# A change to a kernel

A Trainium2 kernel in raw Bass. Each change is traced through the code before it is run; then its result is given, and at the end why.

## The inputs

From the reference program:

~~~python
D_MODEL = 1024
BATCH = 1
SEQ = 256
DEPTH = 1
HEAD_DIM = 64
MOBA_HEADS = 8
MOBA_WIDTH = MOBA_HEADS * HEAD_DIM
MOBA_BLOCK = 256
MOBA_TOPK = 3
MOBA_Q_CHUNK = 16
DIFF_HEADS = 4
DIFF_QK_DIM = HEAD_DIM
DIFF_V_DIM = 2 * HEAD_DIM
DIFF_WIDTH = DIFF_HEADS * DIFF_V_DIM
MIX_WIDTH = MOBA_WIDTH + DIFF_WIDTH
IN_SPLITS = (MOBA_WIDTH, MOBA_WIDTH, MOBA_WIDTH,
             DIFF_HEADS * 2 * DIFF_QK_DIM, DIFF_HEADS * 2 * DIFF_QK_DIM, DIFF_WIDTH)
IN_COLS = sum(IN_SPLITS)
ATTN_Q_BLOCK = 128
ROPE_THETA = 10000.0
EPS = 1e-6
NEG_INF = -1e30
PEER_HEADS = 8
PEER_NKEYS = 128
PEER_EXPERTS = PEER_NKEYS * PEER_NKEYS
PEER_DK = 256
PEER_HALF = PEER_DK // 2
PEER_TOPK = 16
PEER_TOK_CHUNK = 128
MEM_LEN = 256
N_BRANCH = 3
MIX_W = D_MODEL // 2
CONV_K = 3
SB_HEADS = 8
SB_HEAD_DIM = MIX_W // SB_HEADS
SB_BLOCK = 128
RET_HEADS = 4
RET_HEAD_DIM = MIX_W // RET_HEADS
RET_CHUNK = 128
XA_HEADS = 4
XA_HEAD_DIM = D_MODEL // XA_HEADS
D_FF = 4 * D_MODEL
ROPE_BASE = 10000.0
def setup_inputs(seed=0):
    out = dict(first_inputs(seed))
    for name, value in second_inputs(seed + 1).items():
        if name != "x":
            out[name + "_2"] = value
    return out
def setup_inputs(seed=0):
    import zlib
    import numpy as np
    out = dict(_drawn_inputs(seed))
    spreads = {}
    factors = {'attn_norm': 3.49,
     'q_norm_moba': 6.968,
     'k_norm_moba': 8.0,
     'q_norm_diff': 8.0,
     'k_norm_diff': 8.0,
     'lambda_k1': 183.936,
     'lambda_q2': 7.039,
     'lambda_k2': 8.0,
     'moba_out_gain': 7.491,
     'diff_out_gain': 8.0,
     'ffn_norm': 8.0,
     'norm_mix_g_2': 3.257,
     'b_gate_2': 8.0,
     'conv_b_2': 7.764,
     'ret_norm_g_2': 8.0,
     'norm_xa_g_2': 8.0,
     'norm_mem_g_2': 8.0,
     'norm_mlp_g_2': 16.607,
     'final_g_2': 21.632,
     'lambda_q1': 64.0}
    for name, (base, spread) in spreads.items():
        noise = np.random.default_rng([zlib.crc32(name.encode()), seed]).standard_normal(out[name].shape)
        drawn = base * np.exp(spread * noise) if base else spread * noise
        out[name] = __import__('jax').numpy.asarray(drawn.astype(out[name].dtype))
    for name, factor in factors.items():
        out[name] = (out[name] * factor).astype(out[name].dtype)
    return out
~~~

## The kernel

This version passes the check below. Parts that the changes do not touch are left out, as marked.

~~~python
from contextlib import ExitStack
import numpy as np
import concourse.bass as bass
from concourse import mybir
F32 = mybir.dt.float32
F32R = mybir.dt.float32r
U32 = mybir.dt.uint32
ALU = mybir.AluOpType
ACT = mybir.ActivationFunctionType
AX = mybir.AxisListType.X
P = 128
D = 1024
KT = D // P
T = 256
TT = T // P
# ... lines 16 to 21 left out
SC = 384
# ... lines 23 to 29 left out
CHUNK_AT = [16 * (h - AHEAD_HEADS) + at for h in range(AHEAD_HEADS, PEER_H) for at in (3, 7)]
SUB_AT = {16 * (h - AHEAD_HEADS) + 11: h for h in range(AHEAD_HEADS, PEER_H)}
CHUNK_AT += [CHUNK_AT[-1] + 9 + 4 * i for i in range(12)]
HI_AT = {at - 10: i for i, at in enumerate(CHUNK_AT) if at >= 10}
LOW_AT = {max(at - 2, 8): i for i, at in enumerate(CHUNK_AT)}
# ... lines 35 to 37 left out
MIX_AT = [MIX_TURNED + 12 + 2 * i for i in range(4)]
DIAGS = 8
# ... lines 40 to 48 left out
STREAM = [("w_in", 24), ("xk", 4), ("w_out", 8), ("query", 16), ("xv0", 4), ("xv1", 4), ("xk_late", 4),
          ("in_nat", 20), ("in_sqk", 8), ("in_conv", 12), ("in_gate", 24), ("branch", 12), ("w_o", 8),
          ("xq", 8), ("xo", 8), ("mlp_up", 32), ("mlp_down", 32)]
FIRST = {}
N_CHUNKS = 0
for _name, _n in STREAM:
    FIRST[_name] = N_CHUNKS
# ... lines 56 to 77 left out
MOVED = ("w_in", "w_out", "xv0", "xv1", "in_nat", "w_o", "xo", "mlp_down")
BEFORE = {"ffn": "w_out", "mix": "xk_late", "xa": "w_o", "mlp": "xo", "final": "mlp_down"}
HALVES = {"mix": [(0, 0), (1, 0), (0, 1), (1, 1)]}
for _name in ("ffn", "xa", "mlp", "final"):
    HALVES[_name] = [(0, 0), (0, 1), (1, 0), (1, 1)]
NORMS = ["attn", "mem", "ffn", "mix", "xa", "mlp", "final"]
UNSCALED = ("attn", "ffn", "xa", "mlp")
# ... lines 85 to 87 left out
def keys_done(step):
    return sum(n for at, n in KEY_PIECES.items() if at < step)
def plan():
    order = []
    def add(key, chunk=None):
        order.append((key, chunk))
    def norm(name):
        for g in range(4):
            add((name, "hT", g))
# ... lines 97 to 101 left out
    def transposed(name, n, first):
        for c in range(n):
            add((name, c), first + 2 * c + 1)
    norm("attn")
# ... lines 106 to 108 left out
    for step in range(12 + 4):
# ... lines 110 to 112 left out
        if step in KEY_PIECES:
            add(None, FIRST["xk"] + keys_done(step + 1) // KT - 1)
# ... lines 115 to 120 left out
        if step == 1:
            norm("mem")
# ... lines 123 to 136 left out
    norm("ffn")
# ... lines 138 to 143 left out
        for key, chunk in values(n):
# ... lines 145 to 187 left out
    norm("xa")
    transposed("xq", 4, FIRST["xq"])
    for h in range(4):
        add(("xs", h))
    for h in range(5):
        if h < 4:
            add(("xpT", h))
        if h > 0:
# ... lines 196 to 202 stand in the diff
        if key is None:
            last = chunk
            continue
        last = chunk if chunk is not None else last
        results += chunk is None and key[0] != "y"
        if key[0] == "y":
            bank = 4 + 2 * key[1] + key[2]
        else:
            among = key[0] in ("query", "sub", "xv", "xk_late") or key in (("mixh", 0, 0), ("mixh", 0, 1), ("in_nat", 0, 0))
            first = key[0] == "w_in" or key[:2] == ("attn", "hT")
# ... lines 213 to 245 left out
def split_order():
    keys = []
    for name in ("attn", "mem", "mixT", "ffn", "mix", "reT", "sbT", "xa", "xo_h", "mlp"):
        if name == "mix":
            keys += [("mixh", t, q) for t in range(TT) for q in range(2)]
        elif name in NORMS:
            keys += [(name, "hT", g) for g in range(4)]
# ... lines 253 to 255 left out
def build(nc, x_in, mem_in, stream, sub_keys, experts, ffn_rows, c1_in, c2_in, c3_in, fg_in, out):
    at = plan()
    with ExitStack() as ctx:
        sems = {}
        def S(name):
            if name not in sems:
                sems[name] = ctx.enter_context(nc.semaphore(name))
            return sems[name]
        start = -(-nc.sbuf_base // 256) * 256
        place = [0]
        def tensor_at(name, shape, dtype, off):
            return nc.alloc_sbuf_tensor_at(name, [P] + shape, dtype, offset=start + 4 * off)
        def tensor(name, shape, dtype=F32):
            off = place[0]
            place[0] += -(-int(np.prod(shape)) // 8) * 8
            assert start + 4 * place[0] <= nc.sbuf_usable_end
            return tensor_at(name, shape, dtype, off)
        ring = tensor("ring", [RING, CHUNK])
        w_hi_mem = tensor("w_hi", [HOMES[-1]], F32R)
        w_lo_mem = tensor("w_lo", [HOMES[-1]], F32R)
        hT_at = place[0]
        hT_hi = tensor("hT_hi", [KT, T], F32R)
        hT_lo = tensor("hT_lo", [KT, T], F32R)
        arena_at = place[0]
        arena = tensor("arena", [32768])
        xs = tensor("x_res", [TT, D])
# ... lines 282 to 287 stand in the diff
        sb_hl = tensor_at("stick_hl", [2, 4, T], F32R, arena_at + 21376)
        re_hl = tensor_at("ret_hl", [2, 4, T], F32R, arena_at + 14848)
        hid_hl = tensor_at("hidden_hl", [2, 32, T], F32R, arena_at + 16384)
        banks = [ctx.enter_context(nc.psum_tensor(f"bank{b}", [P, 512], F32)) for b in range(8)]
        slot_loaded = [S(f"slot_loaded{s}") for s in range(RING)]
        bank_evacuated = [S(f"bank_evacuated{b}") for b in range(8)]
        chunk_done, result_done = S("chunk_done"), S("result_done")
        def A(off, n):
            return arena[:, off:off + n]
# ... lines 297 to 311 left out
        def w_part(mem, c, cols=slice(0, CHUNK)):
# ... lines 313 to 315 left out
        hT = [(hT_hi[:, k, :], hT_lo[:, k, :]) for k in range(KT)]
        hT_1 = [(first_hT[:, 0, k, :], first_hT[:, 1, k, :]) for k in range(KT)]
        hT_of = {m: hT_1 if m == "ffn" else hT for m in NORMS}
# ... lines 319 to 339 left out
        head_step = [banks[POWER_BANK][:, 16 * g:16 * g + 16] for g in range(4)]
# ... lines 341 to 373 left out
        gate = A(25472, 6144).rearrange("p (n k t) -> p n k t", n=3, k=KT)
        o_stick, o_ret, rsq = tiles(A(11776, 1024)), tiles(A(12800, 1024)), A(13824, 1024)
        brT = [conv_hl, sb_hl, re_hl]
        merge = A(0, 2048).rearrange("p (k t) -> p k t", k=KT)
        c3_parts = [(11264, 0, 512), (16896, 512, 1920), (31616, 2432, 256)]
        o_c3 = {k: A(a + o - first, n) for k, (o, n) in C3.items()
                for a, first, w in c3_parts if first <= o < first + w}
        r_mu, r_ss, r_rs = stats(8), stats(8), stats(8)
        xn2 = tiles(A(0, 2048))
        mkT = A(8192, 2048).rearrange("p (j t) -> p j t", j=8)
        mv = tiles(A(10240, 2048))
        xqT = A(12288, 2048).rearrange("p (j t) -> p j t", j=8)
        xp = A(14336, 2048).rearrange("p (h t n) -> p h t n", h=4, t=TT)
# ... lines 387 to 394 stand in the diff
            bank, uses = at[key][0]
            if uses:
                pe.wait_ge(bank_evacuated[bank], uses)
            return banks[bank]
        def take(eng, key):
            (bank, _), chunk, results, _ = at[key]
            if key[0] == "y":
                eng.wait_ge(S("y_done"), 2 * key[1] + key[2] + 1)
            elif chunk is None:
                eng.wait_ge(result_done, results)
            else:
                eng.wait_ge(chunk_done, chunk + 1)
            return banks[bank]
        def evac_sem(key):
            return bank_evacuated[at[key][0][0]]
        def wait_evacuated(eng, key):
            bank, uses = at[key][0]
            eng.wait_ge(bank_evacuated[bank], uses + 1)
# ... lines 413 to 427 left out
            def link(self, ins):
                self.mark(ins)
                self.sync()
        split_at = split_order()
        def nat_keys(name):
            if name == "y":
                return [(("y", t, half), t, slice(512 * half, 512 * half + 512))
                        for t in range(TT) for half in range(2)]
            return [((name, n, t), t, slice(512 * n, 512 * n + 512)) for n in range(2) for t in range(TT)]
        ADDED = {"ffn": "w_out", "mix": "y", "xa": "w_o", "mlp": "xo", "final": "mlp_down"}
# ... lines 438 to 458 left out
        def _(pe):
            def weight(c, cols):
                return w_part(w_hi_mem, c, cols), w_part(w_lo_mem, c, cols)
            def wait_weight(c):
                pe.wait_ge(S("lo_made"), c + 1)
# ... lines 464 to 467 left out
            def natural(name, kc, n, lhs, first, ready=None):
                out_t = [open_bank(pe, (name, n, t)) for t in range(TT)]
                def pair(i, t):
                    for kk in range(2):
                        k = 2 * i + kk
                        mm = product(out_t[t][:, :], [part[:, t * P:(t + 1) * P] for part in lhs(k)],
                                     weight(first + n * kc + i, slice(kk * 512, (kk + 1) * 512)),
                                     k == 0, k == 2 * kc - 1)
                    return mm
                tail = RING if at[(name, n, 0)][1] is None else 0
                for i in range(kc - tail):
# ... lines 479 to 481 left out
                    for t in range(TT):
                        mm = pair(i, t)
                    mm.then_inc(chunk_done, 1)
                if tail:
                    for i in range(kc - tail, kc):
                        wait_weight(first + n * kc + i)
                        mm = pair(i, 0)
                    mm.then_inc(result_done, 1)
                    for i in range(kc - tail, kc):
                        pair(i, 1).then_inc(chunk_done, 1)
            def transposed_into(out_, c, ready, rhs):
                for k in range(KT):
                    if ready and k % 2 == 0:
                        ready(k // 2)
                    mm = product(out_, weight(c, slice(k * P, (k + 1) * P)), rhs(k), k == 0, k == KT - 1)
                mm.then_inc(chunk_done, 1)
            def transposed(name, pair, ready=None, rhs=lambda k: hT[k]):
                bank = open_bank(pe, (name, pair))
                for j in range(2):
                    c = FIRST[name] + 2 * pair + j
                    wait_weight(c)
                    transposed_into(bank[:, j * T:(j + 1) * T], c, ready if j == 0 else None, rhs)
            def keep_busy(bank, n):
                for _ in range(n):
                    pe.matmul(bank[:, 0:T], ident, ident.unsqueeze(1).to_broadcast([P, 2, P]), start=True, stop=True)
            def turn(key, parts, busy=0, ready=None):
                bank = open_bank(pe, key)
# ... lines 509 to 511 left out
                for i, part in enumerate(parts):
                    mm = pe.transpose(bank[:, i * P:(i + 1) * P], part, ident)
                mm.then_inc(result_done, 1)
            def norm(name, src):
                four = [open_bank(pe, (name, "hT", g)) for g in range(4)]
                for t in range(TT):
                    if name == "attn":
                        pe.wait_ge(S(f"x_loaded{t}"), 16)
                    elif name in UNSCALED:
                        for key, tile, _ in nat_keys(ADDED[name]):
                            if tile == t:
                                wait_evacuated(pe, key)
                    else:
                        pe.wait_ge(S("xn_ready"), 2 * scaled_seq[name] + t + 1)
                    for g in range(4):
                        for i in range(2):
                            k = 2 * g + i
                            mm = pe.transpose(four[g][:, i * T + t * P:i * T + (t + 1) * P],
                                              src[:, t, k * P:(k + 1) * P], ident)
                        if t == TT - 1:
                            mm.then_inc(result_done, 1)
            def normed(name):
                return lambda g: wait_evacuated(pe, (name, "hT", g))
            def h_(k):
                return hT[k]
# ... lines 537 to 539 left out
            norm("attn", xs)
            for n in range(6):
                natural("w_in", 4, n, h_, FIRST["w_in"], normed("attn") if n == 0 else None)
# ... lines 543 to 548 left out
            def score(m, busy=0):
                q, k = (0, 1) if m < 8 else (2, 3)
                pair, r = m % 8 // 2, 64 * (m % 2)
                bank = open_bank(pe, ("score", m))
# ... lines 553 to 557 left out
                pe.matmul(bank[:, P:SC], qkT[q][r:r + 64, pair, P:T], qkT[k][r:r + 64, pair, 0:T],
# ... lines 559 to 563 left out
            def attend(key, probs, v, w):
                bank = open_bank(pe, key)
# ... lines 566 to 573 left out
            def memory(piece):
                i, k = piece // KT, piece % KT
                c = FIRST["xk"] + i
                if i % 2 == 0 and k == 0:
                    xk_banks[i // 2] = open_bank(pe, ("xk", i // 2))
                if k == 0:
                    wait_weight(c)
                mm = product(xk_banks[i // 2][:, i % 2 * T:(i % 2 + 1) * T], weight(c, slice(k * P, (k + 1) * P)),
                             hT[k], k == 0, k == KT - 1)
                if k == KT - 1:
                    mm.then_inc(chunk_done, 1)
            for step in range(16):
# ... lines 586 to 590 left out
                if step == 1:
                    norm("mem", memn)
                    turn_heads(TURN_ORDER[4:6])
                if step in KEY_PIECES:
                    if keys_done(step) == 0:
                        for g in range(4):
                            normed("mem")(g)
# ... lines 598 to 610 left out
            def out_pair(i, t):
                n, g = OUT_CHUNKS[i]
                for kk in range(2):
                    k = 2 * g + kk
                    mm = product(out_banks[n, t][:, :], [part[:, t * P:(t + 1) * P] for part in hT_1[k]],
                                 weight(FIRST["w_out"] + i, slice(kk * 512, (kk + 1) * 512)),
                                 k == 4, k == 3)
                return mm
            turn_mix(0)
            out_banks = {(n, t): open_bank(pe, ("w_out", n, t)) for n in range(2) for t in range(TT)}
            keep_busy(out_banks[0, 0], 4)
            for i in range(6):
# ... lines 623 to 627 left out
                for t in range(TT):
                    mm = out_pair(i, t)
                mm.then_inc(chunk_done, 1)
            for i in range(6, 8):
                wait_weight(FIRST["w_out"] + i)
                mm = out_pair(i, 0)
            mm.then_inc(result_done, 1)
            for i in range(6, 8):
                out_pair(i, 1).then_inc(chunk_done, 1)
            norm("ffn", xs)
            pe.wait_ge(S("subk_loaded"), 16)
            def sub_scores(h):
                wait_evacuated(pe, ("query", h))
                bank = open_bank(pe, ("sub", h))
                for t in range(TT):
                    for w in range(2):
                        i = 2 * t + w
                        mm = pe.matmul(bank[:, i * P:(i + 1) * P], queryT[:, h % 2, w, t * P:(t + 1) * P],
                                       subk[:, 2 * h + w, :], start=True, stop=True)
                mm.then_inc(result_done, 1)
            for kind, h in QUERY_ORDER:
                if kind == "query":
                    transposed("query", h, normed("ffn") if h == 0 else None, h_1)
                else:
                    sub_scores(h)
            def value_chunk(i, xv_banks):
                wait_weight(FIRST["xv0"] + i)
                for tile in range(TT):
                    for kk in range(2):
                        k = 2 * (i % 4) + kk
                        mm = product(xv_banks[tile][:, :], [part[:, tile * P:(tile + 1) * P] for part in hT[k]],
                                     weight(FIRST["xv0"] + i, slice(kk * 512, (kk + 1) * 512)), k == 0, k == KT - 1)
                mm.then_inc(chunk_done, 1)
# ... lines 661 to 664 left out
            def first_columns(i, t, out_):
                wait_weight(FIRST["in_nat"] + i)
                wait_evacuated(pe, ("mixh", t, i // 2))
                for kk in range(2):
                    k = 2 * i + kk
                    mm = product(out_[:, :], [part[:, t * P:(t + 1) * P] for part in hT[k]],
                                 weight(FIRST["in_nat"] + i, slice(kk * 512, (kk + 1) * 512)), k == 0, k == KT - 1)
                return mm
            for t in range(TT):
                y_banks = [open_bank(pe, ("y", t, half)) for half in range(2)]
# ... lines 675 to 677 left out
                for i in range(n_tile):
                    slot = t * n_tile + i
                    if slot in (CHUNK_AT[-12], CHUNK_AT[-8]):
                        xv_banks = [open_bank(pe, ("xv", int(slot == CHUNK_AT[-8]), tile)) for tile in range(TT)]
                    if slot in CHUNK_AT:
                        i_chunk = CHUNK_AT.index(slot)
                        h, j = AHEAD_HEADS + i_chunk // 2, i_chunk % 2
                        if h >= PEER_H + 4:
                            n = h - PEER_H - 4
                            if j == 0:
                                xk_bank = open_bank(pe, ("xk_late", n))
                            wait_weight(FIRST["xk_late"] + 2 * n + j)
                            transposed_into(xk_bank[:, j * T:(j + 1) * T], FIRST["xk_late"] + 2 * n + j, None, h_)
                        elif h >= PEER_H:
                            value_chunk(i_chunk - 2 * (PEER_H - AHEAD_HEADS), xv_banks)
                        else:
                            if j == 0:
                                q_bank = open_bank(pe, ("query", h))
                            wait_weight(FIRST["query"] + 2 * h + j)
                            transposed_into(q_bank[:, j * T:(j + 1) * T], FIRST["query"] + 2 * h + j, None,
# ... lines 698 to 702 left out
                    if slot in MIX_AT:
                        if slot == MIX_AT[0]:
                            first_bank = open_bank(pe, ("in_nat", 0, 0))
                        mm = first_columns(MIX_AT.index(slot), 0, first_bank)
                        if slot == MIX_AT[-1]:
                            mm.then_inc(result_done, 1)
                    pe.wait_ge(S("diag_made"), slot + 1)
                    for half in range(2):
                        mm = pe.matmul(y_banks[half][:, :], diag[:, slot % DIAGS, :],
                                       rows_buf[BUFFER[slot]][:, D + 512 * half:D + 512 * half + 512],
                                       start=(i == 0), stop=(i == n_tile - 1))
                        if i == n_tile - 1:
                            mm.then_inc(S("y_done"), 1)
                    if i < n_tile - 1:
                        mm.then_inc(S("slot_used"), 1)
            turn_rows(1)
            first_bank = open_bank(pe, ("in_nat", 0, 1))
            keep_busy(first_bank, 3)
            for i in range(4):
                first_columns(i, 1, first_bank).then_inc(chunk_done, 1)
# ... lines 723 to 734 left out
            def score_T(key, kT_, qT_):
                bank = open_bank(pe, key)
                pe.matmul(bank[:, 0:T], kT_[:, 0:P], qT_, start=True, stop=True)
                pe.matmul(bank[:, T:SC], kT_[:, P:T], qT_[:, P:T], start=True, stop=True)\
# ... lines 739 to 757 left out
            for h in range(8):
                pe.wait_ge(S("softplus_ready"), h // 4 + 1)
                bank = open_bank(pe, ("cum", h))
                tri, ones = o_c3["tri"], o_c3["ones"]
                pe.matmul(bank[:, 0:P], tri, ebuf[:, h, 0:P], start=True, stop=True)
                pe.matmul(bank[:, P:T], tri, ebuf[:, h, P:T], start=True, stop=False)
                pe.matmul(bank[:, P:T], ones, ebuf[:, h, T:SC], start=False, stop=True)
                pe.matmul(bank[:, T:SC], tri, ebuf[:, h, T:SC], start=True, stop=True).then_inc(result_done, 1)
            for c in range(6, 12):
                transposed("in_gate", c)
            for q in range(2):
                bank = open_bank(pe, ("so", q))
                for i in range(4):
# ... lines 771 to 775 left out
                    pe.matmul(o[:, 64:128], a[:, P:T], v[0], start=True, stop=False)
                    mm = pe.matmul(o[:, 64:128], a[:, T:SC], v[1], start=False, stop=True)
                mm.then_inc(result_done, 1)
# ... lines 779 to 786 left out
            for n in range(3):
# ... lines 788 to 790 left out
                for c in range(2):
                    for half in range(2):
                        ch = FIRST["branch"] + 4 * n + 2 * c + half
                        bank = open_bank(pe, ("branch", n, c, half))
                        wait_weight(ch)
                        for dd in range(2):
                            for k in range(4):
                                mm = product(bank[:, dd * T:(dd + 1) * T],
                                             weight(ch, slice(k * 256 + dd * P, k * 256 + (dd + 1) * P)),
                                             (brT[n][:, 0, k, :], brT[n][:, 1, k, :]), k == 0, k == 3)
                        mm.then_inc(chunk_done, 1)
            for n in range(2):
                natural("w_o", 4, n, h_, FIRST["w_o"], (lambda g: pe.wait_ge(S("merged"), g + 1)) if n == 0 else None)
            norm("xa", xs)
            for c in range(4):
                transposed("xq", c, normed("xa") if c == 0 else None)
# ... lines 807 to 809 left out
            for h in range(4):
                bank = open_bank(pe, ("xs", h))
                for t in range(TT):
                    for kk in range(2):
                        mm = pe.matmul(bank[:, t * T:(t + 1) * T], xqT[:, 2 * h + kk, t * P:(t + 1) * P],
                                       mkT[:, 2 * h + kk, :], start=(kk == 0), stop=(kk == 1))
                mm.then_inc(result_done, 1)
            for step in range(5):
# ... lines 818 to 822 left out
                h = step - 1
                wait_evacuated(pe, ("xpT", h))
                bank = open_bank(pe, ("xo_h", h))
                for dd in range(2):
                    for m in range(2):
                        mm = pe.matmul(bank[:, dd * T:(dd + 1) * T],
                                       mv[:, m, (2 * h + dd) * P:(2 * h + dd + 1) * P], xpT[:, h, m, :],
                                       start=(m == 0), stop=(m == 1))
                mm.then_inc(result_done, 1)
# ... lines 832 to 842 stand in the diff
            made = [0]
            def hi_parts(last):
                while made[0] <= min(last, N_CHUNKS - 1):
                    c = made[0]
                    act.wait_ge(slot_loaded[c % RING], 16 * (c // RING + 1))
                    if c >= RING:
                        act.wait_ge(chunk_done, c - RING + 1)
                    nc.scalar.activation(w_part(w_hi_mem, c), ring[:, c % RING, :], ACT.Copy)\
                      .then_inc(S("hi_made"), 1)
                    made[0] += 1
            def hi_before(key):
                last = at[key][3]
                ahead = last + RING - 1 if last >= 0 else 1
                hi_parts(min(ahead, FIRST["query"] + 2 * AHEAD_HEADS - 1) if key[0] in ("query", "sub") else ahead)
            def copy_out(key, dst, scale=1.0, n=512, last=True, src=None):
                hi_before(key)
                bank = take(act, key)
                ins = nc.scalar.activation(dst, bank[:, 0:n] if src is None else src(bank), ACT.Copy, scale=scale)
                if last:
                    ins.then_inc(evac_sem(key), 1)
            def split_hi(key, dsts, gains=None):
                hi_before(key)
                bank = take(act, key)
                for i, dst in enumerate(dsts):
                    ins = nc.scalar.activation(dst[0], bank[:, i * T:(i + 1) * T], ACT.Copy,
                                               scale=1.0 if gains is None else gains[i])
                ins.then_inc(S("split_hi"), 1)
            def sumsq(name, src, junk, of=range(TT)):
                if name not in HALVES:
                    for t in range(TT):
                        if name == "attn":
                            act.wait_ge(S(f"x_loaded{t}"), 16)
                        nc.scalar.activation(junk[:, t, :], src[:, t, :], ACT.Square,
# ... lines 876 to 879 left out
                for i, (n, t) in enumerate(SUMS[name]):
# ... lines 881 to 886 left out
                    cols = slice(512 * n, 512 * n + 512)
                    nc.scalar.activation(junk[:, t, cols], src[:, t, cols], ACT.Square,
                                         accum_out=ss[name][:, n, t:t + 1]).then_inc(S("sumsq"), 1)
            def sub_out(h):
                hi_before(("sub", h))
                act.wait_ge(S("rstd"), 2 * seq["ffn"] + TT)
                bank = take(act, ("sub", h))
# ... lines 894 to 896 left out
                ins.then_inc(evac_sem(("sub", h)), 1)
            def norm_out(name, gcol):
                for g in range(4):
                    ks = (2 * g, 2 * g + 1)
                    split_hi((name, "hT", g), [hT_of[name][k] for k in ks], [gcol[:, k:k + 1] for k in ks])
# ... lines 902 to 905 left out
            for n in range(6):
                for t in range(TT):
                    hi_before(("w_in", n, t))
                    bank = take(act, ("w_in", n, t))
                    if n < 4:
                        nc.scalar.activation(sq1[n][:, t * 512:(t + 1) * 512], bank[:, :], ACT.Square)\
# ... lines 912 to 946 left out
            def att_square(units, cols):
                for u in units:
                    wait_evacuated(act, ("pv", u))
                nc.scalar.activation(xn[:, :, cols], att[:, :, cols], ACT.Square).then_inc(S("att_squares"), 1)
# ... lines 951 to 953 left out
            for step in range(13):
# ... lines 955 to 964 left out
                if step == 9:
                    att_square(range(8, 12), slice(512, 1024))
# ... lines 967 to 973 left out
            att_square(range(8), slice(0, 512))
# ... lines 975 to 1017 left out
            def mix_half_hi(t):
                for q in range(2):
                    hi_before(("mixh", t, q))
                    bank = take(act, ("mixh", t, q))
                    for i in range(4):
                        k = 4 * q + i
                        ins = nc.scalar.activation(hT_hi[:, k, t * P:(t + 1) * P], bank[:, i * P:(i + 1) * P], ACT.Copy,
# ... lines 1025 to 1074 left out
            def sigmoid_gate(c):
                hi_before(("in_gate", c))
                bank = take(act, ("in_gate", c))
                for i in range(2):
                    j = 2 * c + i
                    ins = nc.scalar.activation(gate[:, j // KT, j % KT, :], bank[:, i * T:(i + 1) * T], ACT.Sigmoid,
                                               bias=con("b_gate")[:, j:j + 1])
                ins.then_inc(evac_sem(("in_gate", c)), 1)
# ... lines 1083 to 1105 left out
            sumsq("xa", xs, xn2, (0,))
            norm_out("xa", con("g_xa"))
            sumsq("xa", xs, xn2, (1,))
            for c in range(4):
                copy_out(("xq", c), xqT[:, 2 * c:2 * c + 2, :])
            for h in range(4):
                hi_before(("xs", h))
                act.wait_ge(S("xmaxes"), h + 1)
                bank = take(act, ("xs", h))
                for t in range(TT):
                    i = 2 * h + t
                    ins = nc.scalar.activation(xp[:, h, t, :], bank[:, t * T:(t + 1) * T], ACT.Exp,
                                               bias=xmax[:, i:i + 1], scale=score_scale[:, t:t + 1], accum_out=xsum[:, i:i + 1])
                ins.then_inc(evac_sem(("xs", h)), 1)
            for h in range(5):
                if h < 4:
                    copy_out(("xpT", h), xpT[:, h, :, :])
                if h > 0:
                    split_hi(("xo_h", h - 1), [hT[2 * h - 2], hT[2 * h - 1]])
            act.dma_start(fgain, fg_in).then_inc(S("fg_loaded"), 16)
# ... lines 1126 to 1140 stand in the diff
            own = Own(pool, "pool_own")
            def rsqrt(dst, src, inv_n, done):
                own.link(nc.gpsimd.tensor_scalar(dst, src, inv_n, EPS, ALU.mult, ALU.add))
                w = dst.shape[1]
                nc.gpsimd.tensor_tensor(dst, dst, minus_half[:, 0:w], ALU.pow).then_inc(done, 1)
            def norm_tile(name, t):
                pool.wait_ge(S("sumsq"), sums_before(name, t))
                dst, first = rstd[name][:, t:t + 1], ss[name][:, 0, t:t + 1]
                if name in HALVES:
                    own.link(nc.gpsimd.tensor_scalar(first, first, 1.0 / D, EPS, ALU.mult, ALU.add))
                    own.link(nc.gpsimd.tensor_scalar(dst, ss[name][:, 1, t:t + 1], 1.0 / D, first, ALU.mult, ALU.add))
                else:
                    own.link(nc.gpsimd.tensor_scalar(dst, first, 1.0 / D, EPS, ALU.mult, ALU.add))
                nc.gpsimd.tensor_tensor(dst, dst, minus_half[:, 0:1], ALU.pow).then_inc(S("rstd"), 1)
            def norm(name):
                if name in BEFORE:
                    lo_parts(LAST[BEFORE[name]] + (RING if name in UNSCALED else 0))
                norm_tile(name, 0)
                if name in BEFORE:
                    lo_parts(LAST[BEFORE[name]] + RING - 2)
                norm_tile(name, 1)
            made = [0]
            def lo_part(c):
                pool.wait_ge(S("hi_made"), c + 1)
                nc.gpsimd.tensor_tensor(w_part(w_lo_mem, c), ring[:, c % RING, :], w_part(w_hi_mem, c).bitcast(F32),
                                        ALU.subtract).then_inc(S("lo_made"), 1)
            def lo_parts(last):
                while made[0] <= min(last, N_CHUNKS - 1):
                    c = made[0]
                    if c in DVE_CHUNKS:
                        i = DVE_CHUNKS.index(c)
                        pool.wait_ge(S("lo_by_dve"), i + 1)
                        nc.gpsimd.memset(lo_mark[:, i:i + 1], 0.0).then_inc(S("lo_made"), 1)
                    else:
                        lo_part(c)
                    made[0] += 1
            own.link(nc.gpsimd.memset(minus_half, -0.5))
            norm("attn")
            lo_parts(FIRST["w_in"] + 15)
            norm("mem")
            lo_parts(FIRST["w_out"] + 2)
            pool.wait_ge(S("att_sums"), 1)
            rsqrt(o_rs[:, 16:24], o_ss[:, 16:24], 1.0 / 128, S("att_rstd"))
            lo_parts(FIRST["w_out"] + 3)
            pool.wait_ge(S("att_sums"), 2)
            rsqrt(o_rs[:, 0:16], o_ss[:, 0:16], 1.0 / 64, S("att_rstd"))
            lo_parts(LAST["w_out"] + 1)
            norm_tile("ffn", 0)
            lo_parts(LAST["w_out"] + 3)
            norm_tile("ffn", 1)
            lo_parts(FIRST["query"] + FIRST_LO - 1)
            def gather(slot):
# ... lines 1193 to 1199 left out
                elif b >= 11:
                    pool.wait_ge(chunk_done, LAST["xk_late"] + 1)
# ... lines 1202 to 1207 left out
            for slot in range(SLOTS):
                if slot in LOW_AT:
                    lo_parts(FIRST["query"] + 2 * AHEAD_HEADS + LOW_AT[slot])
                if slot == CHUNK_AT[-1] + 2 * PEER_K:
                    lo_parts(LAST["xk_late"] + RING)
                if slot == (PEER_H + 2) * PEER_K:
                    norm_tile("mix", 0)
                gather(slot)
            norm_tile("mix", 1)
# ... lines 1217 to 1224 stand in the diff
            v = nc.vector
            def split_lo(key, dsts, gains=None):
                bank = take(dve, key)
                dve.wait_ge(S("split_hi"), split_at[key])
                for i, dst in enumerate(dsts):
                    b = bank[:, i * T:(i + 1) * T]
                    if gains is None:
                        ins = v.tensor_tensor(dst[1], b, dst[0].bitcast(F32), ALU.subtract)
                    else:
                        ins = v.scalar_tensor_tensor(dst[1], b, gains[i], dst[0].bitcast(F32), ALU.mult, ALU.subtract)
                ins.then_inc(evac_sem(key), 1)
# ... lines 1236 to 1239 left out
            def norm_low(name, gcol):
                for g in range(4):
                    ks = (2 * g, 2 * g + 1)
                    split_lo((name, "hT", g), [hT_of[name][k] for k in ks], [gcol[:, k:k + 1] for k in ks])
            def add(key, t, cols):
                bank = take(dve, key)
                if key[0] == "mlp_down":
                    v.scalar_tensor_tensor(xs[:, t, cols], bank[:, :], hidden_scale[:, t:t + 1], xs[:, t, cols],
                                           ALU.mult, ALU.add).then_inc(evac_sem(key), 1)
                    return
                v.tensor_tensor(xs[:, t, cols], xs[:, t, cols], bank[:, :], ALU.add).then_inc(evac_sem(key), 1)
# ... lines 1251 to 1262 left out
            def low_part(c):
                dve.wait_ge(S("hi_made"), c + 1)
                v.tensor_tensor(w_part(w_lo_mem, c), ring[:, c % RING, :], w_part(w_hi_mem, c).bitcast(F32),
                                ALU.subtract).then_inc(S("lo_by_dve"), 1)
# ... lines 1267 to 1292 left out
            for g in range(4):
# ... lines 1294 to 1302 left out
                for t in range(TT):
                    bank = take(dve, ("w_in", g, t))
                    qt = bank[:, :].rearrange("p (h m n) -> p h m n", m=w, n=64)
                    o1 = banks[ROPE_BANK + t][:, :].rearrange("p (h m n) -> p h m n", m=w, n=64)
# ... lines 1307 to 1312 left out
                    v.tensor_tensor(o2[:, :, :, 32:64], qt[:, :, :, 0:32],
                                    sg[:, :, 32:64].unsqueeze(1).to_broadcast([P, nh, w, 32]), ALU.mult)\
                     .then_inc(evac_sem(("w_in", g, t)), 1)
# ... lines 1316 to 1319 left out
                for t in range(TT):
                    turned = banks[ROPE_BANK + t][:, :]
# ... lines 1322 to 1327 left out
                for t in range(TT):
                    ins = v.tensor_tensor(proj1[g][:, t, :].rearrange("p (h n) -> p h n", n=64),
                                          banks[ROPE_BANK + t][:, :].rearrange("p (h n) -> p h n", n=64),
# ... lines 1331 to 1336 left out
            own.link(v.tensor_tensor(lam[:, 4:5], lam[:, 3:4], lam[:, 2:3], ALU.subtract))
# ... lines 1338 to 1346 left out
            for step in range(12 + 3):
                if step < 12:
                    for m in maps_of(HEAD_ORDER[step]):
                        bank = take(dve, ("score", m))
                        for t, cols in ((0, slice(0, P)), (1, slice(P, SC))):
# ... lines 1352 to 1354 left out
                        ins.then_inc(evac_sem(("score", m)), 1)
                if 1 <= step < 13:
# ... lines 1357 to 1361 left out
                    if u >= 8:
                        own.link(v.scalar_tensor_tensor(prec[:, 2 * a + 2:2 * a + 4], prec[:, 2 * a + 2:2 * a + 4],
                                                        lam[:, 5:6], psums[:, 2 * a:2 * a + 2], ALU.mult, ALU.mult))
                        for t, cols in ((0, slice(0, P)), (1, slice(P, SC))):
# ... lines 1366 to 1371 left out
                if 2 <= step < 14 and HEAD_ORDER[step - 2] in TURNED_BY_DVE:
                    u = HEAD_ORDER[step - 2]
                    bank = take(dve, ("pT", u))
                    v.tensor_copy(pT[:, u, :], bank[:, 0:SC]).then_inc(evac_sem(("pT", u)), 1)
# ... lines 1376 to 1384 left out
                if step >= 3:
                    u = HEAD_ORDER[step - 3]
                    bank = take(dve, ("pv", u))
                    a, w = maps_of(u)[0], 64 if u < 8 else P
                    o = u * 64 if u < 8 else 512 + (u - 8) * P
                    v.tensor_tensor(att[:, :, o:o + w], tiles(bank[:, 0:2 * w]),
                                    prec[:, 2 * a:2 * a + 2].unsqueeze(2).to_broadcast([P, 2, w]), ALU.mult)\
                     .then_inc(evac_sem(("pv", u)), 1)
# ... lines 1393 to 1417 left out
            def experts_of(u, first, n, done):
                ks = slice(first, first + n)
# ... lines 1420 to 1496 left out
            def mix_half_lo(t):
                for q in range(2):
                    key = ("mixh", t, q)
                    bank = take(dve, key)
                    dve.wait_ge(S("split_hi"), split_at[key])
                    for i in range(4):
                        k = 4 * q + i
                        ins = v.scalar_tensor_tensor(hT_lo[:, k, t * P:(t + 1) * P], bank[:, i * P:(i + 1) * P],
                                                     con("g_mix")[:, k:k + 1],
                                                     hT_hi[:, k, t * P:(t + 1) * P].bitcast(F32), ALU.mult, ALU.subtract)
                    ins.then_inc(evac_sem(key), 1)
# ... lines 1508 to 1544 left out
            for h in range(8):
                bank = take(dve, ("z", h))
                v.scalar_tensor_tensor(z2[:, h, :], bank[:, 0:SC], 0.125, o_c3["mask"], ALU.mult, ALU.add)\
                 .then_inc(evac_sem(("z", h)), 1)
# ... lines 1549 to 1559 left out
            for h in range(4):
                bank = take(dve, ("rs", h))
                v.tensor_tensor(sT[:, h, :], bank[:, 0:SC], o_c3["decay"][:, h * SC:(h + 1) * SC], ALU.mult)\
                 .then_inc(evac_sem(("rs", h)), 1)
# ... lines 1564 to 1572 left out
            for j in range(4):
                own.mark(v.scalar_tensor_tensor(cv[:, 2, j, 1:T], u[:, j, 0:T - 1], cw[:, 4 + j:5 + j],
                                                cv[:, 2, j, 1:T], ALU.mult, ALU.add))
            own.sync()
            for j in range(4):
                own.mark(v.scalar_tensor_tensor(cv[:, 2, j, 2:T], u[:, j, 0:T - 2], cw[:, j:j + 1],
                                                cv[:, 2, j, 2:T], ALU.mult, ALU.add))
# ... lines 1580 to 1582 left out
            v.tensor_tensor(conv_hl[:, 1], cv[:, 0], conv_hl[:, 0].bitcast(F32), ALU.subtract)\
# ... lines 1584 to 1588 left out
            for h in range(8):
                bank = take(dve, ("cum", h))
                v.tensor_tensor(z2[:, h, :], z2[:, h, :], bank[:, 0:SC], ALU.subtract).then_inc(evac_sem(("cum", h)), 1)
# ... lines 1592 to 1596 left out
            own.link(v.tensor_tensor(oh, oh, r_mu.unsqueeze(2).to_broadcast([P, 8, 128]), ALU.subtract))
# ... lines 1598 to 1612 left out
            for n in range(3):
                for c in range(2):
                    for half in range(2):
# ... lines 1616 to 1619 left out
                        bank = take(dve, key)
                        if n == 0:
                            wait_evacuated(dve, ("in_gate", (n * KT + k) // 2))
                            v.tensor_tensor(merge[:, k:k + 2, :], bank[:, :].rearrange("p (k t) -> p k t", k=2), g2,
                                            ALU.mult).then_inc(evac_sem(key), 1)
                        else:
                            wait_evacuated(dve, ("in_gate", (n * KT + k) // 2))
                            wait_evacuated(dve, ("branch", n - 1, c, half))
                            v.tensor_tensor(g2, bank[:, :].rearrange("p (k t) -> p k t", k=2), g2,
                                            ALU.mult).then_inc(evac_sem(key), 1)
                            wait_evacuated(dve, key)
                            own.mark(v.tensor_tensor(merge[:, k:k + 2, :], merge[:, k:k + 2, :], g2, ALU.add))
                        if n == 2:
                            own.sync()
                            own.link(v.tensor_copy(hT_hi[:, k:k + 2, :], merge[:, k:k + 2, :]))
                            v.tensor_tensor(hT_lo[:, k:k + 2, :], merge[:, k:k + 2, :],
                                            hT_hi[:, k:k + 2, :].bitcast(F32), ALU.subtract).then_inc(S("merged"), 1)
            add_and_scale("xa", None)
            norm_low("xa", con("g_xa"))
            dve.wait_ge(S("rstd"), 2 * seq["xa"] + TT)
            own.link(v.tensor_scalar(score_scale, rstd["xa"], 1.0 / 16, None, ALU.mult))
            for h in range(4):
                bank = take(dve, ("xs", h))
                own.link(v.tensor_reduce(xmax[:, 2 * h:2 * h + 2], tiles(bank[:, :]), AX, ALU.max, negate=True))
                v.tensor_tensor(xmax[:, 2 * h:2 * h + 2], xmax[:, 2 * h:2 * h + 2], score_scale, ALU.mult)\
                 .then_inc(S("xmaxes"), 1)
            for h in range(4):
                wait_evacuated(dve, ("xs", h))
                own.link(v.reciprocal(xrec[:, 2 * h:2 * h + 2], xsum[:, 2 * h:2 * h + 2]))
                own.mark(v.tensor_scalar(xp[:, h, 0, :], xp[:, h, 0, :], xrec[:, 2 * h:2 * h + 1], None, ALU.mult))
                v.tensor_scalar(xp[:, h, 1, :], xp[:, h, 1, :], xrec[:, 2 * h + 1:2 * h + 2], None, ALU.mult)\
                 .then_inc(S("xprobs"), 1)
            for h in range(4):
# ... lines 1653 to 1664 stand in the diff
                dve.wait_ge(S("rstd"), 2 * seq["final"] + t + 1)
                dve.wait_ge(S("fg_loaded"), 16)
                v.scalar_tensor_tensor(y_out[:, t, :], xs[:, t, :], rstd["final"][:, t:t + 1], fgain,
                                       ALU.mult, ALU.mult).then_inc(S("y_ready"), 1)
            add_and_scale("final", to_output)
def natural_chunks(w):
    k, n = w.shape
    w = w.reshape(k // 256, 2, P, n // 512, 512)
# ... lines 1673 to 1680 left out
def columns(vec):
    return np.asarray(vec).reshape(-1, P).T
def tokens(a):
    return a.reshape(TT, P, -1).transpose(1, 0, 2).reshape(P, -1)
def rotary_tables(dim):
    inv = (1.0 / (np.float32(10000.0) ** (np.arange(0, dim, 2, dtype=np.float32) / np.float32(dim)))).astype(np.float32)
    ang = (np.arange(T, dtype=np.float32)[:, None] * inv[None, :]).astype(np.float32)
# ... lines 1688 to 1705 left out
def kernel(**inputs):
# ... lines 1707 to 1714 left out
    cb, cc, ch, sq, sk, sv, rq, rk, rv, rg = seg
    parts = {
# ... lines 1717 to 1720 left out
        "in_sqk": transposed_chunks(np.concatenate([sq, sk], 1)),
# ... lines 1722 to 1731 left out
        "mlp_up": transposed_chunks(a["w_up_2"][0]),
        "mlp_down": natural_chunks(a["w_down_2"][0]),
# ... lines 1734 to 1738 left out
        np.eye(P, dtype=f), rows(np.arange(16, dtype=f)), columns(a["attn_norm"]), columns(a["ffn_norm"]),
# ... lines 1740 to 1762 left out
    return r.results[0]["out"].reshape(1, T, D)
~~~

## The check

Each version is built for the chip and then run in the instruction-level simulator with its race detector on. The run must end, and the outputs must be finite and agree with the reference within bounds. A version can fail by a data race, a semaphore race, a deadlock, NaN or inf, wrong values, a read of memory that it has not written, or a refusal by the build. The simulator fills memory that was never written with NaN and refuses most reads of bytes that still belong to an earlier tile.

## Change 1, to the kernel above

~~~diff
--- before.py
+++ after.py
@@ -196,7 +196,8 @@
             add(("xo_h", h - 1))
     natural("xo", 2, 4, FIRST["xo"])
     norm("mlp")
-    transposed("mlp_up", 16, FIRST["mlp_up"])
+    for c in range(32):
+        add(("mlp_up", c), FIRST["mlp_up"] + c)
     natural("mlp_down", 2, 16, FIRST["mlp_down"])
     table, results, last, turn, uses = {}, 0, -1, 0, [0] * 8
     for key, chunk in order:
@@ -282,6 +283,7 @@
         diag_mem = tensor("diag", [DIAGS * P])
         stat = tensor("stat", [448])
         c1 = tensor("c1", [N_C1])
+        hT_both = tensor_at("hT_both", [2, KT, T], F32R, hT_at)
         late_rows = tensor_at("late_rows", [2 * KT * T], F32, hT_at)
         first_hT = tensor_at("first_hT", [2, KT, T], F32R, arena_at + 2048)
         conv_hl = tensor_at("conv_hl", [2, 4, T], F32R, arena_at + 23424)
@@ -387,8 +389,8 @@
         xpT = A(16384, 2048).rearrange("p (h m t) -> p h m t", h=4, m=2)
         xmax, xsum, xrec = stats(8), stats(8), stats(8)
         score_scale, hidden_scale = stats(TT), stats(TT)
-        relu = [A(2048 + 512 * i, 512) for i in range(4)]
-        square = [A(4096 + 512 * i, 512) for i in range(4)]
+        relu = [A(2048 + 256 * i, 256) for i in range(8)]
+        low_sum = [A(4096 + 256 * i, 256) for i in range(2)]
         y_out = tiles(A(6144, 2048))
         fgain = A(10240, 1024)
         def open_bank(pe, key):
@@ -832,11 +834,22 @@
             for n in range(2):
                 natural("xo", 4, n, h_, FIRST["xo"], (lambda g: wait_evacuated(pe, ("xo_h", g))) if n == 0 else None)
             norm("mlp", xs)
-            for c in range(16):
-                transposed("mlp_up", c, normed("mlp") if c == 0 else None)
+            for c in range(32):
+                bank = open_bank(pe, ("mlp_up", c))
+                wait_weight(FIRST["mlp_up"] + c)
+                for k in range(KT):
+                    if c == 0 and k % 2 == 0:
+                        normed("mlp")(k // 2)
+                    hi, lo = weight(FIRST["mlp_up"] + c, slice(k * P, (k + 1) * P))
+                    if k:
+                        pe.matmul(bank[:, 0:T], lo, hT_hi[:, k, :], start=False, stop=False)
+                    mm = pe.matmul(bank[:, :], hi, hT_both[:, :, k, :], start=(k == 0), stop=(k == KT - 1))
+                    if k == 0:
+                        pe.matmul(bank[:, 0:T], lo, hT_hi[:, k, :], start=False, stop=False)
+                mm.then_inc(chunk_done, 1)
             for n in range(2):
                 natural("mlp_down", 16, n, lambda k: (hid_hl[:, 0, k, :], hid_hl[:, 1, k, :]), FIRST["mlp_down"],
-                        (lambda i: pe.wait_ge(S("hidden"), i + 1)) if n == 0 else None)
+                        (lambda i: wait_evacuated(pe, ("mlp_up", 2 * i + 1))) if n == 0 else None)
         @block.scalar
         def _(act):
             own = Own(act, "act_own")
@@ -1126,15 +1139,15 @@
             sumsq("mlp", xs, xn2, (0,))
             norm_out("mlp", con("g_mlp"))
             sumsq("mlp", xs, xn2, (1,))
-            for c in range(16):
-                if c >= 4:
-                    act.wait_ge(S("hidden"), c - 3)
+            for c in range(32):
+                if c >= 8:
+                    wait_evacuated(act, ("mlp_up", c - 8))
                 hi_before(("mlp_up", c))
-                bank = take(act, ("mlp_up", c))
-                own.link(nc.scalar.activation(relu[c % 4], bank[:, :], ACT.Relu))
-                nc.scalar.activation(hid_hl[:, 0, 2 * c:2 * c + 2, :],
-                                     relu[c % 4].rearrange("p (j t) -> p j t", j=2), ACT.Square)\
-                  .then_inc(evac_sem(("mlp_up", c)), 1)
+                act.wait_ge(S("up_sums"), c + 1)
+                bank = banks[at["mlp_up", c][0][0]]
+                nc.scalar.activation(relu[c % 8], bank[:, 0:T], ACT.Relu).then_inc(S("relu"), 1)
+                act.wait_ge(S("relu"), c + 1)
+                nc.scalar.activation(hid_hl[:, 0, c, :], relu[c % 8], ACT.Square).then_inc(S("hidden_hi"), 1)
             sumsq("final", xs, xn2)
         @block.gpsimd
         def _(pool):
@@ -1217,8 +1230,11 @@
             lo_parts(FIRST["in_gate"] + 11 + RING + 4)
             pool.wait_ge(S("ret_sums"), 1)
             rsqrt(r_rs, r_ss, 1.0 / 128, S("ret_rstd"))
-            for name in ("xa", "mlp", "final"):
-                norm(name)
+            norm("xa")
+            lo_parts(FIRST["mlp_down"] + 7)
+            for t in range(TT):
+                norm_tile("mlp", t)
+            norm("final")
         @block.vector
         def _(dve):
             own = Own(dve, "dve_own")
@@ -1653,12 +1669,20 @@
                 split_lo(("xo_h", h), [hT[2 * h], hT[2 * h + 1]])
             add_and_scale("mlp", None)
             norm_low("mlp", con("g_mlp"))
-            for c in range(16):
-                wait_evacuated(dve, ("mlp_up", c))
-                r, sq = relu[c % 4], square[c % 4]
-                own.link(v.tensor_tensor(sq, r, r, ALU.mult))
-                v.tensor_tensor(hid_hl[:, 1, 2 * c:2 * c + 2, :], sq.rearrange("p (j t) -> p j t", j=2),
-                                hid_hl[:, 0, 2 * c:2 * c + 2, :].bitcast(F32), ALU.subtract).then_inc(S("hidden"), 1)
+            for c in range(32 + 1):
+                if c < 32:
+                    bank = take(dve, ("mlp_up", c))
+                    own.link(v.tensor_copy(low_sum[c % 2], bank[:, T:2 * T]))
+                    v.tensor_tensor(bank[:, 0:T], bank[:, 0:T], low_sum[c % 2], ALU.add).then_inc(S("up_sums"), 1)
+                if c > 0:
+                    key = ("mlp_up", c - 1)
+                    bank = banks[at[key][0][0]]
+                    dve.wait_ge(S("relu"), c)
+                    own.link(v.scalar_tensor_tensor(bank[:, 0:T], bank[:, 0:T], 0.0, relu[(c - 1) % 8],
+                                                    ALU.max, ALU.mult))
+                    dve.wait_ge(S("hidden_hi"), c)
+                    v.tensor_tensor(hid_hl[:, 1, c - 1, :], bank[:, 0:T], hid_hl[:, 0, c - 1, :].bitcast(F32),
+                                    ALU.subtract).then_inc(evac_sem(key), 1)
             dve.wait_ge(S("rstd"), 2 * seq["mlp"] + TT)
             own.link(v.tensor_tensor(hidden_scale, rstd["mlp"], rstd["mlp"], ALU.mult))
             def to_output(t):
~~~

### Trace

1. The hunks in order.
- Plan: 16 paired keys become 32 keys `("mlp_up", c)`, one chunk and one PSUM bank each.
- `hT_both`: a new name of shape [2, KT, T], F32R, at `hT_at`.
- `relu` becomes 8 buffers of 256, at arena 2048 to 4096. `square` is replaced by 2 `low_sum` buffers at 4096 to 4608.
- TensorE: two matmuls per k, one over the whole bank. The `mlp_down` wait moves from `hidden` to `bank_evacuated`.
- ScalarE: new semaphores `up_sums`, `relu` and `hidden_hi`. `take` and the evacuation increment are removed.
- GpSimd: `norm("mlp")` is replaced by `lo_parts(FIRST["mlp_down"] + 7)` and two `norm_tile` calls.
- VectorE: a 33-trip loop that sums the halves in PSUM, squares in place and increments the evacuation semaphore.

2. The GpSimd reach. `lo_parts(last)` runs up to chunk D+7, where D = `FIRST["mlp_down"]`, U = `FIRST["mlp_up"]` and D = U+32 by `STREAM`. Each `lo_part(c)` waits `hi_made >= c + 1`. Only after D+7 does `norm_tile("mlp", t)` increment `rstd`. The removed `norm("mlp")` went only to `LAST["xo"] + RING`, which is U-1+RING.

3. Does ScalarE make hi part D+7 without needing `rstd["mlp"]`? `hi_before(key)` makes parts up to `last + RING - 1`. For `("mlp_up", c)`, `last` is U+c, provided the left-out tail of `plan` stores the loop's `last` as field 3. At c = 31 the reach is D+RING-2. The definition of `RING` is left out, so both cases are followed.
- With RING of 9 or more, D+7 is made inside the loop.
- With a smaller RING, the loop stops short of D+7. The next printed ScalarE line is `sumsq("final", xs, xn2)`.

4. What `sumsq("final", ...)` does first is in the left-out lines 876 to 879. The printed code limits the possibilities. The only printed callers of `hi_parts` go through `hi_before`, and 32 `mlp_down` chunks need hi parts after the loop in either version. No key between `mlp_up` and the end has a printed ScalarE `hi_before`, so those parts come from inside `sumsq`. For key `("mlp_down", 0, t)`, `last` is D+15, or the carried-over D-1 when the chunk is None. The step that follows tests the wait chain itself.

5. The wait chain for hi part D+7. `hi_parts` waits `chunk_done >= c - RING + 1`, so TensorE must finish chunk D+7-RING. That needs `lo_made` for chunks below D+7, which GpSimd makes in order before it blocks on D+7. It also needs `ready(i)`, which is `wait_evacuated(pe, ("mlp_up", 2i+1))`. VectorE meets that wait inside its loop, and `dve.wait_ge(S("rstd"), 2 * seq["mlp"] + TT)` stands after the loop. No matmul of `mlp_up` or `mlp_down` reads `rstd["mlp"]`, since "mlp" is in `UNSCALED`. The first use is `hidden_scale`, read by `add` after chunk D+15. GpSimd reaches `norm_tile("mlp")` at D+7 and `norm("final")` resumes the lo parts. One gap remains: a chunk in `DVE_CHUNKS` at or below D+7 whose `low_part` comes after that `rstd` wait would block. `DVE_CHUNKS` is left out, and no `low_part` call is printed there.

6. The sums that `norm_tile("mlp")` reads. It waits on `sumsq`, incremented by the ScalarE calls before the loop. `ss["mlp"]` and `rstd["mlp"]` are indexed per name, so the later read meets the same data.

7. The loop across three engines.
- c = 0: TensorE increments `chunk_done` to U+1. VectorE `take` passes, copies and adds, and `up_sums` = 1. ScalarE first runs `hi_before` up to U+RING-1, which needs `chunk_done >= U`, already met. Relu gives `relu` = 1 and Square gives `hidden_hi` = 1.
- VectorE trip 1 takes chunk U+1 first, which needs lo part U+1 and a second bank. Lo part U+1 needs hi part U+1, which `hi_before` at c = 0 reaches with RING of 2 or more. Key 0 then finishes.
- c = 10: ScalarE waits for key 2 to be evacuated, which is done in VectorE trip 3. `hi_before` needs `chunk_done >= U+10`, chunk 9, whose weights were made earlier.
- Trip 32 only finishes key 31.

Key c+1 must not share the bank of key c, or `open_bank` would wait for an evacuation that follows `take(c+1)`. The bank rotation is left out. The `turn` counter and `natural`, which opens two consecutive keys at once, both require distinct banks for neighbours.

8. PSUM accesses to one bank. The order is matmuls, `chunk_done`, VectorE copy, `own.link`, add, `up_sums`, ScalarE Relu read, `relu`, VectorE in-place write, `own.link`, subtract, evacuation. `dve.wait_ge(S("relu"), c)` at trip c orders the write to key c-1's bank after ScalarE's read. Square touches only SBUF. Each VectorE instruction has one PSUM tensor input, and those that write to PSUM write a 4-byte dtype, as the Trainium skill, "PSUM — Partial Sum Buffer", requires. The add and the later in-place op are ordered through `up_sums` and `relu`.

9. The increment on TensorE. At k = 7 the order is the `lo` matmul and then `mm`, so `mm` is last. The Trainium skill, "TensorE: Matmul & The Clock Gate", states that matmuls start and end in program order. At k = 0 the whole-bank matmul with `start=True` comes first and sets the bits on all 512 columns, and the `lo` matmul then adds. The moving operand is 2 x 256 = 512 columns, which fills one bank. The sum is hi·hi + lo·hi + hi·lo, and max(x,0)·relu(x) is relu squared.

10. SBUF reuse.
- `low_sum[c % 2]`: the copy of trip c+2 follows the add of trip c. Between them stands `dve.wait_ge(S("relu"), c+1)` in trip c+1, which implies `up_sums >= c+1`.
- `relu[c % 8]`: its readers are the Square and the in-place op of key c-8. The evacuation of key c-8 follows both, through `hidden_hi` and `own.link`.
- Could `wait_evacuated(act, c-8)` be met by another increment? A later use of that bank increments the semaphore only after this one, through `open_bank`.

11. `mlp_down` chunk i reads `hid_hl` k = 2i and 2i+1 but waits only for key 2i+1. For the hi part of 2i, `hidden_hi >= 2i+2` was awaited before that evacuation. For the lo part of 2i, the subtract of trip 2i+1 is followed on VectorE by linked instructions in trip 2i+2. The body of `Own.sync` is left out. The queue is strict FIFO and those waits lie between the two subtracts. Also, `natural` opens banks behind their last evacuations.

12. The new name `hT_both`. `hT_hi` takes 2048 words at `hT_at` and `hT_lo` the next 2048, so the layout matches [2, KT, T]. The bytes are written under `hT_hi` and `hT_lo` by `norm_out` and `norm_low`. Nothing writes under `hT_both`. `normed("mlp")(k // 2)` orders the read after `split_lo`, which waited `split_hi`, so there is no timing race. The simulator refuses most reads of bytes that still belong to an earlier tile. The other aliases, such as `hid_hl`, `conv_hl` and `first_hT`, are written under their own name before they are read. `hT_both` is the one printed alias that is read with its last writer under a different name. The Trainium skill does not say how ownership is tracked for tensors placed at one address.

13. Weighing. The semaphore chains, PSUM order and arithmetic close on printed lines, and the deadlock checks rest partly on left-out definitions. The read of `hT_both[:, :, k, :]` happens on every schedule at c = 0, k = 0. Its bytes were last written through `hT_hi` and `hT_lo`, and no line closes the ownership question. That read is met before any possible hang near D+7. The forecast is a refused read of bytes held under another tensor, with a pass as the main alternative.

Verdict before the run: it reads memory that it has not written, or goes out of bounds (chance of passing: 42 in 100).

### Result

The version read memory that it had not written, or went out of bounds.

~~~text
RuntimeError: Attempt to read data for sbuf tensor hT_both_59 (id: 16) accessed memory that's potentially conflicting with
  - hT_hi_52 (line 268, 
~~~

## Trying a fix

Step 12 found this fault: the refused read of `hT_both_59` is the matmul operand `hT_both[:, :, k, :]`, and `hT_hi_52`, allocated at line 268, is the name that owns the bytes. The cut list likely goes on with `hT_lo`. Writers and readers must share one allocation.

~~~diff
--- before.py
+++ after.py
@@ -276,6 +276,6 @@
         w_lo_mem = tensor("w_lo", [HOMES[-1]], F32R)
         hT_at = place[0]
-        hT_hi = tensor("hT_hi", [KT, T], F32R)
-        hT_lo = tensor("hT_lo", [KT, T], F32R)
+        hT_both = tensor("hT_both", [2, KT, T], F32R)
+        hT_hi, hT_lo = hT_both[:, 0], hT_both[:, 1]
         arena_at = place[0]
         arena = tensor("arena", [32768])
@@ -284,5 +284,4 @@
         stat = tensor("stat", [448])
         c1 = tensor("c1", [N_C1])
-        hT_both = tensor_at("hT_both", [2, KT, T], F32R, hT_at)
         late_rows = tensor_at("late_rows", [2 * KT * T], F32, hT_at)
         first_hT = tensor_at("first_hT", [2, KT, T], F32R, arena_at + 2048)
~~~

`hT_hi` and `hT_lo` become views of the tensor that the wide matmul reads, so every write lands under its name. The space stays 2 x 2048 words at `hT_at`, and `conv_hl[:, 1]` shows that such a view is accepted. A left-out line might use `hT_hi` as a tensor rather than a view. A race at the low part of `hid_hl` in `mlp_down`, or a wait closed only by left-out lines, may have been hidden. A pass is likelier. Chance of passing: 77 in 100.

The patched version passed the check.

The run confirms that one tensor over these bytes ends the refusal; no schedule other than the simulated one is shown, nor was the patched version run on a chip. The patch only quiets the check: addresses, waits and instructions stay as they were. It gives up nothing of the change. "every write lands under its name" holds for writes through `hT_hi` and `hT_lo`; `late_rows` is still a separate tensor at `hT_at`.

## Why change 1 failed

The rule comes from the check: the simulator refuses most reads through one tensor of bytes that still belong to another. Before the change, products read these bytes through `hT_hi` and `hT_lo`, the names that `hT_of` gives their writers.

Only the checker objects. By the code the addresses coincide, and `normed("mlp")(k // 2)` waits for `split_lo`, which waited on `split_hi`, so a chip would read the intended values (not run).

The trace in hindsight. Step 12 decided it, and the message settles its doubt about ownership at a shared address.

Step 11's "`natural` opens banks behind their last evacuations" is true of the code but does not settle key 2i: each call of `natural` opens two banks once, before its chunk loop, and which `mlp_up` keys those waits cover depends on the left-out bank rotation.

Steps 3, 4, 5, 7 and 11 rested on left-out lines (`RING`, `sumsq`, `DVE_CHUNKS`, the bank rotation, `Own.sync`). Step 4's placing of hi parts inside `sumsq` was a guess. Its count of 32 `mlp_down` hi parts after the loop contradicts step 3: with a reach of D+RING-2 at c = 31, RING-1 of them are made inside the loop. The patched version leaves those waits unchanged and passes, so the simulator met no deadlock near D+7 and reported no race on `hid_hl`.

To carry over. When a change places a new tensor name over existing SBUF tensors in order to read them as one operand, check under which name those bytes were last written before each read. If they still belong to one of the old names, the simulator refuses most such reads even when addresses and waits are right; one tensor with slices for the old names passed.
